# A change to a kernel

A Trainium2 kernel in Tile. Each change is traced through the code before it is run; then its result is given, and at the end why.

## The inputs

From the reference program:

~~~python
D_MODEL = 2048
BATCH = 1
SEQ = 512
DEPTH = 1
HEAD_DIM = 64
A_HEADS = 8
A_WIDTH = A_HEADS * HEAD_DIM
DILATED_PAIRS = ((128, 1), (512, 4), (2048, 16))
B_WIDTH = 512
CONV_WIDTH = 31
C_Q_HEADS = 16
C_KV_HEADS = 2
C_WIDTH = C_Q_HEADS * HEAD_DIM
C_WINDOW = 128
MIX_WIDTH = A_WIDTH + B_WIDTH + C_WIDTH
IN_WIDTHS = (A_WIDTH, A_WIDTH, A_WIDTH,
             B_WIDTH, B_WIDTH,
             C_WIDTH, C_KV_HEADS * HEAD_DIM, C_KV_HEADS * HEAD_DIM)
IN_WIDTH = sum(IN_WIDTHS)
D_FF = -(-(8 * D_MODEL) // (3 * 256)) * 256
BLOCK = 128
EPS = 1e-6
kernel_name = "hybrid_dilated_conformer_swa_sink_block"
_drawn_inputs = setup_inputs
def setup_inputs(seed: int = 0) -> dict:
    key = jax.random.key(seed)
    ks = jax.random.split(key, 17)
    f32 = jnp.float32
    nrm = lambda k, shp: jax.random.normal(k, shp, dtype=f32)
    return {
        "x": nrm(ks[0], (BATCH, SEQ, D_MODEL)),
        "norm1_g": 1.0 + 0.02 * nrm(ks[1], (DEPTH, D_MODEL)),
        "w_in": nrm(ks[2], (DEPTH, D_MODEL, IN_WIDTH)) * D_MODEL ** -0.5,
        "a_q_g": 1.0 + 0.02 * nrm(ks[3], (DEPTH, HEAD_DIM)),
        "a_k_g": 1.0 + 0.02 * nrm(ks[4], (DEPTH, HEAD_DIM)),
        "conv_w": nrm(ks[5], (DEPTH, CONV_WIDTH, B_WIDTH)) * CONV_WIDTH ** -0.5,
        "conv_b": 0.02 * nrm(ks[6], (DEPTH, B_WIDTH)),
        "conv_ln_g": 1.0 + 0.02 * nrm(ks[7], (DEPTH, B_WIDTH)),
        "conv_ln_b": 0.02 * nrm(ks[8], (DEPTH, B_WIDTH)),
        "c_q_g": 1.0 + 0.02 * nrm(ks[9], (DEPTH, HEAD_DIM)),
        "c_k_g": 1.0 + 0.02 * nrm(ks[10], (DEPTH, HEAD_DIM)),
        "c_sinks": 0.5 * nrm(ks[11], (DEPTH, C_Q_HEADS)),
        "w_out": nrm(ks[12], (DEPTH, MIX_WIDTH, D_MODEL)) * MIX_WIDTH ** -0.5,
        "norm2_g": 1.0 + 0.02 * nrm(ks[13], (DEPTH, D_MODEL)),
        "w_gate": nrm(ks[14], (DEPTH, D_MODEL, D_FF)) * D_MODEL ** -0.5,
        "w_up": nrm(ks[15], (DEPTH, D_MODEL, D_FF)) * D_MODEL ** -0.5,
        "w_down": nrm(ks[16], (DEPTH, D_FF, D_MODEL)) * D_FF ** -0.5,
    }
def setup_inputs(seed=0):
    import zlib
    import numpy as np
    out = dict(_drawn_inputs(seed))
    spreads = {}
    factors = {'norm1_g': 6.191,
     'a_q_g': 8.0,
     'a_k_g': 8.0,
     'conv_b': 17.287,
     'conv_ln_g': 35.366,
     'conv_ln_b': 36.42,
     'c_q_g': 8.0,
     'c_k_g': 8.0,
     'c_sinks': 200.0,
     'norm2_g': 12.438}
    for name, (base, spread) in spreads.items():
        noise = np.random.default_rng([zlib.crc32(name.encode()), seed]).standard_normal(out[name].shape)
        drawn = base * np.exp(spread * noise) if base else spread * noise
        out[name] = __import__('jax').numpy.asarray(drawn.astype(out[name].dtype))
    for name, factor in factors.items():
        out[name] = (out[name] * factor).astype(out[name].dtype)
    return out
~~~

## The kernel

This version passes the check below. Parts that the changes do not touch are left out, as marked.

~~~python
from collections import defaultdict
from contextlib import ExitStack
import concourse.bass as bass
import concourse.tile as tile
from concourse import mybir
from concourse._compat import with_exitstack
from concourse.masks import make_identity
F32 = mybir.dt.float32
F32R = mybir.dt.float32r
I32 = mybir.dt.int32
AF = mybir.ActivationFunctionType
ALU = mybir.AluOpType
P = 128
T = 512
NT = T // P
D = 2048
KT = D // P
HD = 64
HALF = (slice(0, HD), slice(HD, 2 * HD))
EPS = 1e-6
BIG = -1.0e30
NF = 44
F_CHUNKS = [44]
N_IN = 30
HEAD4 = 4
TAPS = 31
NB = 4
OUT_ORDER = (list(range(16)), [n + o for n in range(6) for o in (0, 8)] + [6, 7, 14, 15])
TAPS_FROM, TAPS_FAST, TAP_TICKS = 19, 47, 1.8
TAPS_2 = 6
V_AHEAD = 2
WARM = 8
PAUSE_FROM, TAP_PAUSE = 205, 9
SQ, KW, VD, TD, EV = 3, 4, 4, 2, 1
C_TICKS = (1, 6, 2, 2, 2, 2, 4, 1, 5)
A_TICKS = (0, 7, 2, 1, 3, 1, 3, 1, 2)
# ... lines 37 to 43 stand in the diff
SUMS_AT = {1: [(-4, -3, 0, 2)], 2: [(-5, -2, 1, 5), (-3, -1, 2, 6)]}
RAW_PLAIN = "22b sb 21 22a 11 sa 12".split()
RAW_BUFS = 7
RAW_EARLY = 5
SPLIT_BUFS = 3
X_AHEAD = 8
SPLIT_AHEAD = 2
ORDER = (5, 1, 7, 6, 2, 4, 3)
TH = T // 2
NJ = KT // 2
# ... lines 54 to 60 stand in the diff
N_DOWN = N_TURNED + 8
RINGS = {"22": ("22a", "x0", "22b"), "s": ("sa", "sb", "x1"), "21": ("21", "x2"), "1": ("11", "12", "x3")}
LAID = (5, 7, 6, 4, 3, 1, 2)
C_G1, C_G2, C_CW, C_CB, C_LG, C_LB, C_QK, C_SINK, C_ALL = 0, 16, 32, 156, 160, 164, 168, 172, 188
class Ticks:
    def __init__(self):
        self.now = 0
        self.due = defaultdict(list)
    def after(self, n, fn, *args):
        self.due[self.now + n].append((fn, args))
    def tick(self):
        for fn, args in self.due.pop(self.now, []):
            fn(*args)
        self.now += 1
    def drain(self):
        while self.due:
            self.tick()
class Heads(dict):
    def __init__(self, shared):
        super().__init__()
        self.shared = shared
    def __missing__(self, key):
        return self.shared[key]
@with_exitstack
def kernel_body(ctx: ExitStack, tc: tile.TileContext, xT, wi, wo, wgu, wd, cst_in, outT):
    nc = tc.nc
    cp = ctx.enter_context(tc.tile_pool(name="consts", bufs=1))
    wp = ctx.enter_context(tc.tile_pool(name="weights", bufs=1))
    sp = ctx.enter_context(tc.tile_pool(name="slots", bufs=N_SLOTS))
    xp = ctx.enter_context(tc.tile_pool(name="wide", bufs=1))
    ctx.enter_context(tc.manual_schedule())
    psum = {}
    def open_banks(**pools):
        if "stack" in psum:
            psum.pop("stack").close()
        psum["stack"] = ctx.enter_context(ExitStack())
        for name, bufs in pools.items():
            psum[name] = psum["stack"].enter_context(
                tc.tile_pool(name=f"{name}{len(pools)}", bufs=bufs, space=bass.MemoryType.PSUM))
    psum["tiles"] = ctx.enter_context(tc.tile_pool(name="tiles", bufs=COLUMN_BANKS, space=bass.MemoryType.PSUM))
    open_banks(banks=8 - COLUMN_BANKS)
    ticks = Ticks()
    def slot(name, dt=F32, cols=T):
        return sp.tile([P, cols], dt, name=name, tag="s")
    def wide(i, name, dt=F32):
        return xp.tile([P, 2 * T], dt, name=name, tag=f"x{i}")
    def bank(name, cols=T):
        return psum["banks"].tile([P, cols], F32, name=name, tag="b")
    def column(name):
        return psum["tiles"].tile([P, T], F32, name=name, tag="c")
    units = [wi[0][:, :T], wi[0][:, T:]] + [wi[u] for u in range(1, 2 * N_IN)]
    units += [wo[2 * n + half] for half in range(2) for n in OUT_ORDER[half]]
    entries, works = [], []
    sums = defaultdict(list)
    raws, held = {}, {}
    def take(buf, key, n=1024):
        assert buf not in held
        held[buf] = key
        if buf[0] == "x":
            raws[key] = (wide(int(buf[1]), f"w{key}"), n)
        else:
            raws[key] = (wp.tile([P, 1024], F32, name=f"w{key}", tag=f"raw{buf}", bufs=1), n)
        return raws[key][0]
    def drop(key):
        for buf in [b for b, k in held.items() if k == key]:
            held.pop(buf)
        return raws.pop(key)
    for u, unit in enumerate(units):
        entries.append((RAW_PLAIN[u % RAW_BUFS], u, [unit]))
        works.append((u, True, nc.vector))
# ... lines 131 to 134 left out
    def down_group(name, n, subs):
# ... lines 136 to 138 left out
        for ks in (("21", "22"), ("11",), ("12",)):
            for i in range(many):
                for k in ks:
                    entries.append((ring(k if k[0] == "2" else "1"), key[k, i], subs[i][k]))
        for i in range(many):
            into[i] = ring("s")
        def add(i, to, a, b, last=None):
            def go():
                out = raws[key[to, i]][0] if to == a else take(into[i], key[to, i], n)
# ... lines 148 to 152 left out
        for i in range(many):
            at_sum = FIRST_SUMS_AT[i] if name == "w0" else SUMS_AT[many][i]
            for d, args in zip(at_sum, (("s", "21", "22"), ("21", "21", "11"), ("s", "s", "11", "11"),
                                        ("s", "s", "12"))):
                sums[u + d].append(add(i, *args))
        for k, last in (("s", False), ("11", False), ("21", True), ("s", False), ("12", True), ("22", True), ("s", True)):
            works.extend((key[k, i], last, None) for i in range(many))
    def down_block(n, half, first, count, tiles=1):
        return [bass.AP(tensor=wd.tensor, offset=wd.offset + (n * P * NF + half * NP + first) * P,
                        ap=[[NF * P, P], *([[P * NF * P, tiles]] if tiles > 1 else ()), [1, count * P]])]
    def set_of(g):
        return (g + 1) // 2 % 2
# ... lines 165 to 167 left out
    for g in range(G_STEPS):
        down_group(f"w{g}", 8 * P, [{f"{i + 1}{k + 1}": wide_block(g, i, k, J_SET * set_of(g) + 2 * sub)
                                     for i in range(2) for k in range(2)} for sub in range(2)])
    for t in range(N_DOWN):
        if t < N_TURNED:
            subs = [(4 * (t % 2), BY * (t // 2) + i, 2, 4) for i in range(0, BY, 2)]
# ... lines 174 to 179 left out
    at = {"entry": 0, "split": 0, "use": 0}
# ... lines 181 to 221 left out
    def sums_now():
        for fn in sums.pop(at["use"], ()):
            fn()
    def next_unit(ahead=SPLIT_AHEAD, split=split_up_to):
# ... lines 226 to 230 left out
        return splits.pop(u)
# ... lines 232 to 238 left out
    def load_first(k):
        x = slot(f"x{k}")
        nc.sync.dma_start(x, xT[k])
        xs.append(x)
# ... lines 243 to 263 left out
    def stat_rows(out, src, rhs):
        for i in range(NT):
            nc.tensor.matmul(out[:, i], src[:, i * P:(i + 1) * P], rhs, start=True, stop=True)
    def turned_rows(src, name):
        b = bank(name)
        for i in range(NT):
# ... lines 270 to 273 left out
    def spread(src4, name, b=None):
        b = bank(name) if b is None else b
        for i in range(NT):
            nc.tensor.transpose(b[:, i * P:(i + 1) * P], src4[:, i:i + 1].to_broadcast([P, P]), ident)
        return b
    def small(name, cols=NT):
        return cp.tile([P, cols], F32, name=name, tag="small", bufs=24)
# ... lines 281 to 287 left out
    nc.gpsimd.iota(di, pattern=[[-1, T]], base=3 * P, channel_multiplier=1)
    di2 = slot("di2", I32)
    nc.gpsimd.iota(di2, pattern=[[0, NT], [-1, P]], base=0, channel_multiplier=1)
    def masks():
# ... lines 292 to 299 left out
        nc.vector.scalar_tensor_tensor(mult_a, df, 0.0, mult_a, op0=ALU.is_ge, op1=ALU.mult)
        nc.vector.tensor_scalar(bias_a, mult_a, 0.0, BIG, op0=ALU.is_equal, op1=ALU.mult)
        nc.vector.tensor_copy(df, di2)
        nc.vector.tensor_scalar(bias_c, df[:, :P], 0.0, BIG, op0=ALU.is_lt, op1=ALU.mult)
        nc.vector.tensor_scalar(later_keys, df[:, :P], 0.0, None, op0=ALU.is_gt)
        nc.vector.tensor_scalar(earlier, df[:, :2 * P], 0.0, None, op0=ALU.is_lt)
        for i in range(2):
            nc.vector.scalar_tensor_tensor(gqk[:, i:i + 1], col(C_QK + 2 * i), 8.0, col(C_QK + 2 * i + 1),
                                           op0=ALU.mult, op1=ALU.mult)
        nc.vector.tensor_scalar(nsink, cst[:, C_SINK:C_SINK + 16], -1.0, None, op0=ALU.mult)
    h_hi, h_lo = [], []
    for _ in range(WARM):
# ... lines 312 to 314 left out
    def scaled(x, g, tag, k):
        if k < N_WIDE:
            both = wide(k, f"{tag}{k}", F32R)
            hi, lo = both[:, :T], both[:, T:]
        else:
            hi, lo = slot(f"{tag}h{k}", F32R), slot(f"{tag}l{k}", F32R)
        nc.scalar.activation(hi, x, AF.Copy, scale=g)
        nc.vector.scalar_tensor_tensor(lo, x, g, hi.bitcast(F32), op0=ALU.mult, op1=ALU.subtract)
# ... lines 323 to 330 left out
    def token_scale(acc, n, name, b=None):
        if b is None:
            b = turned_rows(acc, name)
        else:
            stat_rows(b[:, :, None], acc, ones)
        v, r = small(name + "v"), small(name + "r")
        nc.vector.tensor_scalar(v, b, 1.0 / n, EPS, op0=ALU.mult, op1=ALU.add)
        nc.gpsimd.tensor_tensor(r, v, nhalf[:, :NT], op=ALU.pow)
        return v, r
# ... lines 340 to 346 left out
    for k in range(KT):
# ... lines 348 to 358 left out
        hi, lo = h_hl.pop(k)
        h_hi.append(hi)
        h_lo.append(lo)
        for i in range(NT):
            s = slice(i * P, (i + 1) * P)
            mm3(g4[i], hi[:, s], lo[:, s], wh[:, o:o + T], wl[:, o:o + T], k == 0, k == KT - 1)
        o += T
    xs = None
    c64 = cp.tile([P, NT], F32, name="c64")
    r1b = slot("r1b")
    v1, r1 = token_scale(ssum, D, "n1")
    nc.vector.tensor_scalar(c64, v1, HD * EPS, None, op0=ALU.mult)
# ... lines 371 to 394 left out
    def tap(j, i):
        w = TAPS - 1 - i
        c = col(C_CW + j * TAPS + w)
        if i == 0:
            yconv[j] = slot(f"y{j}")
            nc.vector.tensor_scalar(yconv[j], hconv[j], c, col(C_CB + j), op0=ALU.mult, op1=ALU.add)
        else:
            nc.vector.scalar_tensor_tensor(yconv[j][:, i:], hconv[j][:, :T - i], c, yconv[j][:, i:],
                                           op0=ALU.mult, op1=ALU.add)
        if i == TAPS - 1:
            hconv.pop(j)
# ... lines 406 to 414 left out
    def ln_mean():
# ... lines 416 to 418 left out
        for n in ("hi", "lo"):
            nc.tensor.matmul(b, part[:, :P], ln.pop(n), start=n == "hi", stop=n == "lo")
    def ln_center():
        b = ln.pop("mu")
# ... lines 423 to 428 left out
    def ln_var():
        ln["r"] = token_scale(ln.pop("s"), 512, "lv")[1]
    def ln_out(mix):
# ... lines 432 to 434 left out
        for j in range(NB):
            nc.scalar.activation(yconv[j], yconv[j], AF.Silu, bias=col(C_LB + j), scale=col(C_LG + j))
# ... lines 437 to 439 left out
    def head_scales(b, name, then):
        raw = slot(name + "raw")
        nc.scalar.copy(raw, b)
        def flip():
            b2 = bank(name + "f")
            for i in range(NT):
# ... lines 446 to 451 left out
        def total(sq):
            v = cp.tile([P, NT, 2], F32, name=name + "v", tag="hsv", bufs=3)
            nc.vector.tensor_reduce(v.rearrange("p a b -> p (a b)"), sq.rearrange("p (a b) -> p a b", b=HD),
                                    axis=mybir.AxisListType.X, op=ALU.add)
            nc.vector.tensor_add(v, v, c64[:, :, None].to_broadcast([P, NT, 2]))
            ticks.after(1, power, v)
        def power(v):
            r = cp.tile([P, NT, 2], F32, name=name + "r", tag="hsr", bufs=4)
# ... lines 460 to 480 left out
    def do_k(box, b, name, gi):
# ... lines 482 to 485 left out
        both = []
        def widen(r):
            wide = slot(name + "wide")
            nc.scalar.copy(wide.rearrange("p (a b c) -> p a b c", a=NT, b=2),
                           r[:, :, :, None].to_broadcast([P, NT, 2, HD]))
            ticks.after(1, flip, wide)
        def flip(wide):
            b2 = bank(name + "t")
            for i in range(NT):
                nc.tensor.transpose(b2[:, i * P:(i + 1) * P], wide[:, i * P:(i + 1) * P], ident)
            ticks.after(1, scale, b2)
        def scale(b2):
            for h in range(2):
                both.append(slot(f"{name}{h}"))
                nc.vector.scalar_tensor_tensor(both[h][HALF[h]], raw[HALF[h]], gqk[HALF[h], gi:gi + 1], b2[HALF[h]],
                                               op0=ALU.mult, op1=ALU.mult)
            ticks.after(1, twin)
        def twin():
            for h in range(2):
                nc.sync.dma_start(both[h][HALF[1 - h]], both[h][HALF[h]])
            ticks.after(TD, high)
        def high():
            box["k"] = [(slot(f"{name}h{h}", F32R), slot(f"{name}l{h}", F32R)) for h in range(2)]
            for h in range(2):
                nc.scalar.copy(box["k"][h][0], both[h])
            ticks.after(1, low)
        def low():
            for h, (hi, lo) in enumerate(box["k"]):
                nc.vector.tensor_sub(lo, both[h], hi.bitcast(F32))
            if gi == 1:
                box["k0"] = [slot(f"{name}0{h}", F32R, 2 * P) for h in range(2)]
                for k0, src in zip(box["k0"], both):
                    nc.scalar.copy(k0[:, :P], src[:, :P])
                    nc.vector.tensor_sub(k0[:, P:], src[:, :P], k0[:, :P].bitcast(F32))
    def load_v(box, j):
        name = f"av{j}"
        t = slot(name + "s")
        nc.sync.dma_start(t.rearrange("p (i c) -> p i c", i=NT),
                          bass.AP(tensor=vd.tensor, offset=vd.offset + j * P, ap=[[T, P], [P * T, NT], [1, P]]))
        src = t.rearrange("p (a b c) -> p a b c", a=NT, b=2)
        def high():
            box["v"] = [slot(f"{name}{h}", F32R).rearrange("p (a b c) -> p a b c", a=NT, b=2) for h in range(2)]
# ... lines 528 to 535 left out
    def do_v(box, b, name):
        vs = slot(name + "s")
        nc.vector.tensor_mul(vs, b, r1b)
        def flip():
            b2 = bank(name + "t")
            for i in range(NT):
                nc.tensor.transpose(b2[:, i * P:(i + 1) * P], vs[:, i * P:(i + 1) * P], ident)
            ticks.after(1, high, b2.rearrange("p (a b c) -> p a b c", a=NT, b=2))
        def high(src):
            box["v"] = [slot(f"{name}{h}", F32R).rearrange("p (a b c) -> p a b c", a=NT, b=2) for h in range(2)]
            full = slot(name + "w").rearrange("p (a b c) -> p a b c", a=NT, b=2)
# ... lines 547 to 550 left out
        def low(src, full):
            for h, v in enumerate(box["v"]):
                nc.vector.tensor_sub(v[:, :, 1 - h], src[:, :, h], v[:, :, h].bitcast(F32))
            step = slot(name + "d").rearrange("p (a b c) -> p a b c", a=NT, b=2)
            nc.vector.tensor_sub(step[:, 1:], full[:, :NT - 1], src[:, 1:])
            ticks.after(1, step_high, step)
        def step_high(step):
            box["dv"] = [slot(f"{name}d{h}", F32R).rearrange("p (a b c) -> p a b c", a=NT, b=2) for h in range(2)]
# ... lines 559 to 572 left out
    class Head:
# ... lines 574 to 580 left out
        def start(self, t0):
            _, _, step, s1, sx, s2, *_ = C_TICKS if self.grouped else A_TICKS
# ... lines 583 to 604 left out
        def top(self, u):
# ... lines 606 to 618 left out
            for i, k0, n, o in reversed(self.us[u]):
                if self.grouped and i:
                    continue
                other = with_kl if self.grouped else bias_a[:, T - n:]
                nc.vector.tensor_tensor_reduce(b[:, o:o + n], b[:, o:o + n], other,
                                               op0=ALU.add, op1=ALU.max, scale=1.0, scalar=-3.0e38,
# ... lines 625 to 627 left out
            if self.grouped:
                s = slice(0, NT)
            nc.vector.scalar_tensor_tensor(nm[:, s], mx[:, s], -1.0, rq[:, s, h], op0=ALU.mult, op1=ALU.mult)
            if self.grouped:
                nc.vector.tensor_scalar(nm, nm, nsink[:, self.number:self.number + 1], None, op0=ALU.min)
        def exps(self, u):
            b, rq, h, s = self.banks.pop(u), self.box["rq"], self.h, self.tiles(u)
            e = self.es[u] = self.es[0] if self.grouped and u else slot(f"{self.name}e{u}")
            for i, k0, n, o in self.us[u]:
                to, src, acc = e[:, o:o + n], b[:, o:o + n], {}
                if self.grouped:
                    to, src = e[:, i * P:(i + 1) * P], b[:, o + n - P:o + n]
                    acc = dict(accum_out=self.den[:, i:i + 1])
                nc.scalar.activation(to, src, AF.Exp, bias=self.nm[:, i:i + 1], scale=rq[:, i, h:h + 1], **acc)
            if self.grouped and u == 1:
                nc.scalar.activation(self.mx, self.nm, AF.Exp, bias=col(C_SINK + self.number))
        def norm(self, u):
            e, den, rd, s = self.es[u], self.den, self.rd, self.tiles(u)
            for i, k0, n, o in self.us[u]:
                nc.vector.scalar_tensor_tensor(e[:, o:o + n], e[:, o:o + n], 1.0, mult_a[:, T - n:],
                                               op0=ALU.mult, op1=ALU.mult, accum_out=den[:, i:i + 1])
            nc.vector.reciprocal(rd[:, s], den[:, s])
            for i, k0, n, o in self.us[u]:
                nc.gpsimd.tensor_scalar(e[:, o:o + n], e[:, o:o + n], rd[:, i:i + 1], None, op0=ALU.mult)
# ... lines 652 to 663 left out
    def attention(box, mi):
# ... lines 665 to 668 left out
        def head(h):
            one = Head("a", box, mi, h, None)
            one.stats(cp.tile([P, 4, NT], F32, name=f"{mi}{h}d", tag="soft", bufs=2))
# ... lines 672 to 722 left out
    def grouped_attention(two):
# ... lines 724 to 727 left out
        def heads(h):
            pair = [Head("c", box, mi, h, numbers[h]) for box, mi, numbers in two]
            name, box = pair[0].name, two[0][0]
            d = cp.tile([P, 4, 2, NT], F32, name=f"{name}d2", tag="softs", bufs=2)
# ... lines 732 to 734 left out
            def norm():
                _, top, den, rd = (d[:, i].rearrange("p k i -> p (k i)") for i in range(4))
                nc.vector.tensor_add(den, den, d[:, 0].rearrange("p k i -> p (k i)"))
                nc.vector.reciprocal(rd, den)
                for k, one in enumerate(pair):
                    own = one.es[0].rearrange("p (i k) -> p i k", k=P)
                    nc.gpsimd.tensor_mul(own, own, one.rd[:, :, None].to_broadcast([P, NT, P]))
# ... lines 742 to 757 left out
            def earlier_part(part, t, p):
                out = before[part, t] = slot(f"{name}b{part}{t}", F32R)
                o = 2 * P if t == 0 else 0
                nc.gpsimd.tensor_mul(out[:, o:].rearrange("p (i k) -> p i k", k=P),
                                     p[:, o:].bitcast(F32).rearrange("p (i k) -> p i k", k=P),
                                     later_keys[:, None].to_broadcast([P, (T - o) // P, P]))
# ... lines 764 to 805 left out
    def split_mix(name):
        if name not in m_hi:
            m = mix.pop(name)
# ... lines 809 to 812 left out
    vd = tc.dram_tile([NT, P, T], F32, name="vd")
    def keep_v(i, b):
        t = slot(f"vt{i}")
        nc.scalar.activation(t, b, AF.Copy, scale=r1[:, i:i + 1])
# ... lines 817 to 834 left out
    boxes, waiting = {}, []
    for name in PROJ[HEAD4:]:
# ... lines 837 to 850 left out
        elif what == "v":
# ... lines 852 to 854 left out
        if what == "q":
            if kind == "a":
                load_v(box, int(j))
                attention(boxes.pop(j), kind + j)
                continue
            waiting.append((box, kind + j, (int(j), int(j) + 8)))
# ... lines 861 to 865 left out
    ssum2 = slot("ssum2")
# ... lines 867 to 872 left out
    ops, opening_ops = {}, {}
    x2d = {n: tc.dram_tile([P, T], F32, name=f"x2d{n}") for n in range(KT)}
    hd = {j: tc.dram_tile([P, 7 * T], F32, name=f"hd{j}") for j in range(NJ)}
    for buf in ("x1", "x3"):
        held[buf] = "ops"
    def halves(t):
        return t[:, :TH], t[:, TH:]
    def operand(q, j, src):
        if q == 5 and j < N_WIDE:
            if j % 2 == 0:
                opening_ops[j] = wide(j + 1, f"h5_{j}", F32R)
            t = ops[q, j] = opening_ops[j - j % 2][:, j % 2 * T:(j % 2 + 1) * T]
        else:
            t = ops[q, j] = slot(f"h{q}_{j}", F32R)
        hi, lo = (by_block(v) for v in halves(t))
# ... lines 888 to 890 left out
        ticks.after(1, nc.sync.dma_start, hd[j][:, LAID.index(q) * T:(LAID.index(q) + 1) * T], t.bitcast(F32))
    def by_block(v):
        return v.rearrange("p (b a c) -> p a b c", b=2, c=32)
    h2, tops = {}, {}
    def residual(n, b, half):
        if half == 0:
            t = x2[n] = xr.pop(n)
# ... lines 898 to 906 left out
    def scale_x2(n):
        t = x2.pop(n)
        h2[n], sq = slot(f"h2_{n}"), slot(f"sr{n}")
        nc.scalar.activation(h2[n], t, AF.Copy, scale=col(C_G2 + n))
        if n < KT - 1:
            nc.scalar.activation(sq if n else ssum2, t, AF.Square)
            ticks.after(1, add_x2, n, sq)
        else:
            nc.vector.tensor_add(ssum2, ssum2, h2.pop("square"))
            ticks.after(1, nc.scalar.activation, sq, t, AF.Square)
            add_x2(n, sq)
    def add_x2(n, sq):
        j = n % NJ
        eng = nc.gpsimd if n < KT - 2 else nc.vector
        if n < NJ:
            tops[j] = slot(f"ta{j}")
            (h11, h12), n1 = halves(h2[j]), tops[j][:, :TH]
            eng.tensor_sub(n1, h11, h12)
            ticks.after(1, operands, j, (1, h11), (5, n1))
        else:
            (h11, h12), (h21, h22) = halves(h2.pop(j)), halves(h2.pop(n))
            ta, tb = tops.pop(j), slot(f"tb{j}")
            n3, (n2, n4) = ta[:, TH:], halves(tb)
            eng.tensor_sub(n3, h12, h22)
            eng.tensor_sub(n2, n3, h11)
            eng.tensor_add(n4, n2, h21)
            if n < KT - 1:
                ticks.after(1, operands, j, (7, n3), (6, n2), (2, h21))
                ticks.after(2, operands, j, (4, n4), (3, h22))
            else:
                ticks.after(0, operands, j, (7, n3), (6, n2))
                ticks.after(1, eng.tensor_add, ssum2, ssum2, sq)
                ticks.after(2, operands, j, (2, h21), (4, n4), (3, h22))
        if n == NJ - 1:
            ticks.after(1, nc.vector.tensor_add, ssum2, ssum2, sq)
        elif n == KT - 2:
            h2["square"] = sq
        elif 0 < n < KT - 1:
            ticks.after(1, eng.tensor_add, ssum2, ssum2, sq)
    def operands(j, *made):
        for q, src in made:
            operand(q, j, src)
    def split_rows(k):
        for name in ROWS[k:k + 3]:
            if name in mix:
                split_mix(name)
    def first_two(half, *ns):
        two = [((bank if i else column)(f"o{half}_{n}"), *next_unit(SPLIT_AHEAD - i)) for i, n in enumerate(ns)]
        for kk in range(8):
            k = 8 * half + kk
            row = ROWS[k]
            while row not in m_hi and row not in mix:
                ticks.tick()
            split_rows(k)
            s = slice(kk * P, (kk + 1) * P)
            for b, wh, wl in two:
                mm3(b, wh[:, s], wl[:, s], m_hi[row], m_lo[row], kk == 0, kk == 7)
            ticks.tick()
        for i, n in enumerate(ns):
            residual(n, two[i][0], half)
            if half == 0:
                load_x(i + 2)
    load_x(0)
    load_x(1)
    late.append(True)
    for half in range(2):
        for i, n in enumerate(OUT_ORDER[half]):
            if i < 2:
                if i == 0:
                    first_two(half, *OUT_ORDER[half][:2])
                continue
            if half == 1 and i == 2:
                split_up_to(at["use"] + 1)
                ticks.drain()
                b = None
                open_banks(banks=4 - COLUMN_BANKS, high=2)
            b = column(f"o{half}_{n}")
            wh, wl = next_unit()
            for kk in range(8):
                k = 8 * half + kk
                row = ROWS[k]
                while row not in m_hi and row not in mix:
                    ticks.tick()
                split_rows(k)
                s = slice(kk * P, (kk + 1) * P)
                mm3(b, wh[:, s], wl[:, s], m_hi[row], m_lo[row], kk == 0, kk == 7)
                if kk % 4 == 3 or (half == 1 and n == KT - 1 and kk % 2):
                    ticks.tick()
            residual(n, b, half)
            if half == 0:
                load_x(i + 2)
                if i >= 8 and ROWS[i] in mix:
                    split_mix(ROWS[i])
        for row in ROWS[8 * half:8 * half + 8]:
            if half == 0:
                m_hi.pop(row), m_lo.pop(row)
# ... lines 1003 to 1014 stand in the diff
    flip = [1]
    def run(queue):
        for fn, *args in queue.pop(0) if queue else ():
            fn(*args)
    def later(n, fn, *args, queue=evacs):
        while len(queue) <= n:
            queue.append([])
        queue[n].append((fn, *args))
    class Block:
        def __init__(self, name, m):
            self.name = name
            self.banks = dict(zip((5, 1, 7, 6), outs if m == 0 else (outs[3], outs[1], outs[2], outs[0])))
            self.banks.update({3: self.banks[5], 4: self.banks[7], 2: self.banks[1]})
        def multiply(self, q, w, xs, first=0, last=True):
            wh, wl = w
            b = self.banks[q]
            at = [(x, slice(j * P, (j + 1) * P)) for j, x in enumerate(xs, first)]
            if q == 3 and getattr(self, "tail", False):
                terms = [(w, x[:, part], s) for w, part in ((wh, slice(0, TH)), (wh, slice(TH, T)), (wl, slice(0, TH)))
                         for x, s in at]
                for n, (lhs, rhs, s) in enumerate(terms):
                    nc.tensor.matmul(b[:, :TH], lhs[:, s], rhs, start=False, stop=n == len(terms) - 1,
                                     skip_group_check=True)
                later(0, self.done, q)
                return
            begin = first == 0 and q in (5, 1, 6, 7)
            for low in ((0, 1) if flip[0] else (1, 0)):
                for x, s in at:
                    out, lhs, rhs = (b[:, TH:], wl, x[:, :TH]) if low else (b, wh, x)
                    nc.tensor.matmul(out, lhs[:, s], rhs, start=begin, stop=last and low == flip[0] and x is xs[-1],
                                     skip_group_check=True)
                    begin = False
            flip[0] = 1 - flip[0]
            if last:
                later(0, self.done, q)
        def both(self, q, out):
            nc.vector.tensor_reduce(out, self.banks[q].rearrange("p (a b) -> p b a", a=2),
                                    axis=mybir.AxisListType.X, op=ALU.add)
        def add(self, q, out, first=None, sign=nc.vector.tensor_add):
            main, rest = halves(self.banks[q])
            sign(out, out if first is None else first, main)
            sign(out, out, rest)
    class Pair:
        def __init__(self, p):
            self.name, self.p = f"f{p}", p
        def load(self, side, d):
            t = slot(f"{self.name}{side}")
            nc.sync.dma_start(t.rearrange("p (k a x) -> p k a x", k=2, a=4),
                              bass.AP(tensor=d.tensor, offset=d.offset + self.p % 2 * P * 64,
                                      ap=[[64, P], [P * T, 2], [32 * T, 4], [1, 64]]))
            setattr(self, side, t)
        def sums1(self):
            self.ta, self.tb = slot(f"{self.name}ta"), slot(f"{self.name}tb")
            (c12, c21), (c22, c11), (n1, n3) = halves(self.l), halves(self.r), halves(self.ta)
            nc.gpsimd.tensor_sub(n1, c11, c12)
            nc.gpsimd.tensor_sub(n3, c12, c22)
        def sums2(self):
            (c12, c21), (c22, c11) = halves(self.l), halves(self.r)
            (n1, n3), (n2, n4) = halves(self.ta), halves(self.tb)
            nc.gpsimd.tensor_sub(n2, n3, c11)
            nc.gpsimd.tensor_add(n4, n2, c21)
        def piece(self, at, src):
            n = src.shape[-1] // TH
# ... lines 1078 to 1081 left out
            for k in range(n):
                q, s = LAID[at + k], slice(k * TH, (k + 1) * TH)
                t = slot(f"a{q}_{self.p}", F32R)
# ... lines 1085 to 1087 left out
                later(0, nc.sync.dma_start, od[self.p][:, (at + k) * T:(at + k + 1) * T], t.bitcast(F32),
                      queue=extras)
# ... lines 1090 to 1100 left out
    yd = {n: tc.dram_tile([2, P, T], F32, name=f"yd{n}") for n in range(0, KT, 2)}
    def load_y(t):
        if N_TURNED <= t < N_DOWN:
            for n in (t - N_TURNED, t - N_TURNED + 8):
                y[n], x2[n] = slot(f"y{n}"), slot(f"x2_{n}")
                d = yd[n - n % 2]
                nc.sync.dma_start(y[n].rearrange("p (k a x) -> p k a x", k=2, a=4),
                                  bass.AP(tensor=d.tensor, offset=d.offset + n % 2 * P * 64,
                                          ap=[[64, P], [P * T, 2], [32 * T, 4], [1, 64]]))
                nc.sync.dma_start(x2[n], x2d[n])
    class Turned:
# ... lines 1112 to 1121 left out
        def multiply(self, i, sub, w, xs):
            wh, wl = (v.rearrange("p (n j d) -> p j n d", n=4, j=2) for v in w)
            to = [b.rearrange("p (n d) -> p n d", n=4) for b in self.banks(i)]
            lows, highs = slice(TH, T), slice(0, TH)
# ... lines 1126 to 1128 left out
            for n, (h, j, x, v) in enumerate(todo):
                nc.tensor.matmul(to[h], x[:, h * P:(h + 1) * P], v[:, j], start=sub == 0 and h not in started,
                                 stop=sub == 1 and n in (len(todo) - 1, len(todo) - 1 - len(xs)))
                started.add(h)
            if sub == 1:
                later(0, self.done, ORDER[i], self.banks(i))
        def pair(self, name):
            return [slot(f"{name}{h}") for h in range(2)]
        def done(self, q, banks):
            y, name = self.y, f"Y{self.t}"
            y11, y12, y21, y22 = (y.get(k) for k in ("11", "12", "21", "22"))
            for h, b in enumerate(banks):
                if q == 5:
                    if self.first:
                        for k in ("12", "22"):
                            y.setdefault(k, []).append(slot(f"{name}_{k}{h}"))
# ... lines 1145 to 1149 left out
                elif q == 1:
                    if self.first:
                        y.setdefault("11", []).append(slot(f"{name}_11{h}"))
# ... lines 1153 to 1157 left out
                elif q == 7:
                    if self.first:
                        y.setdefault("21", []).append(slot(f"{name}_21{h}"))
# ... lines 1161 to 1164 left out
                elif q == 6:
# ... lines 1166 to 1173 left out
            if q == 6:
# ... lines 1175 to 1177 left out
                for h in range(2):
                    later(2, nc.gpsimd.tensor_sub, y22[h], y22[h], self.u[h], queue=extras)
                self.u = None
            if self.last:
                for part in {2: ("11",), 4: ("21",), 3: ("12", "22")}.get(q, ()):
                    for half in range(2):
                        n = 2 * self.turns if self.t % 2 else (0, 0, 0, 0, 0, 1, 1, 2)[self.turns]
                        later(n, self.turn, part, half, queue=extras)
                        self.turns += 1
        def turn(self, at, half):
            z = slot(f"z{self.t}_{at}{half}")
            to = z.rearrange("p (b h c) -> p b h c", b=8, h=2)
            for h in range(2):
                nc.vector.transpose(to[:, :, h], self.y[at][h][:, half * TH:(half + 1) * TH].rearrange("p (c b) -> p b c", b=8))
            n = 8 * (at[0] == "2") + 4 * (self.t % 2) + 2 * half
            later(0, nc.sync.dma_start, yd[n][int(at[1]) - 1], z, queue=extras)
            if half == 1:
                self.y.pop(at)
    class Wide(Turned):
        def __init__(self, g, before):
            self.g, self.at, self.first = g, 7 * g, g % 2 == 0
            self.t = f"w{g}"
            self.y, self.u = ({}, []) if self.first else (before.y, before.u)
            self.zd = None if self.first else [tc.dram_tile([2, P, T], F32, name=f"zd{g}_{k}") for k in range(2)]
        def done(self, q, banks):
            y, u, name = self.y, self.u, f"G{self.g}"
            if self.first:
                if q in (5, 1, 7):
                    new = y[{5: "12", 1: "11", 7: "21"}[q]] = self.pair(f"{name}_{q}")
                    for t, b in zip(new, banks):
                        (nc.vector.tensor_copy if q == 1 else nc.scalar.copy)(t, b)
                if q == 7:
                    y["22"] = self.pair(f"{name}_22")
                    for t, b, y12 in zip(y["22"], banks, y["12"]):
                        nc.vector.tensor_sub(t, b, y12)
                if q == 6:
                    u.extend(self.pair(f"{name}u"))
                    for t, b, y11 in zip(u, banks, y["11"]):
                        nc.vector.tensor_add(t, y11, b)
            else:
                for to, op in {5: (("12", nc.vector.tensor_add), ("22", nc.vector.tensor_sub)),
                               1: (("u", nc.vector.tensor_add), ("11", nc.vector.tensor_add)),
                               7: (("21", nc.vector.tensor_add), ("22", nc.vector.tensor_add)),
                               6: (("u", nc.vector.tensor_add),)}.get(q, ()):
                    for t, b in zip(u if to == "u" else y[to], banks):
                        op(t, t, b)
            if q in (2, 4, 3):
                for t, b in zip(y[{2: "11", 4: "21", 3: "12"}[q]], banks):
                    nc.vector.tensor_add(t, t, b)
            if self.first:
                return
            def shift(to, op):
                for t, v in zip(y[to], u):
                    op(t, t, v)
                if to == "12":
                    u.clear()
            if q == 6:
                shift("22", nc.gpsimd.tensor_sub)
                later(0, shift, "21", nc.gpsimd.tensor_sub, queue=extras)
                later(1, shift, "12", nc.gpsimd.tensor_add, queue=extras)
            for part in {6: ("22",), 2: ("11",), 4: ("21",), 3: ("12",)}.get(q, ()):
                later(1, self.finish, part, queue=extras)
            if q == 3:
                for k, at in enumerate(PIECES_AT):
                    one = Pair(self.g - 1 + k)
                    later(1, one.load, "r", self.zd[1], queue=extras)
                    later(4, one.load, "l", self.zd[0], queue=extras)
                    for n, piece in zip(at, (one.sums1, one.sums2, one.piece3, one.piece4, one.piece1, one.piece2)):
                        later(n, piece, queue=extras)
        def finish(self, at):
            y, half = self.y.pop(at), int(at[1]) - 1
# ... lines 1249 to 1261 stand in the diff
    class Down(Block):
        def __init__(self, t):
            super().__init__(f"d{t}", t % 2)
            self.n = t - N_TURNED
            self.tail = t == N_DOWN - 1
            pair = (self.n, self.n + 8)
            self.y1, self.y2 = [y.pop(n) for n in pair]
            for n, into in zip(pair, (self.y1, self.y2)):
                later(1, nc.gpsimd.tensor_add, into, into, x2.pop(n), queue=extras)
        def store(self, n, t, cols):
            def go():
                nc.sync.dma_start(outT[n][:, cols], t[:, cols])
            if self.tail:
                go()
            else:
                later(0, go, queue=extras)
        def done(self, q):
            one, two = slice(0, TH), slice(TH, T)
            if q == 1:
                self.u = slot(f"{self.name}u")
                self.u1, self.u2 = halves(self.u)
                self.both(1, self.u1)
            elif q == 7:
                self.add(7, self.y2[:, two])
                self.add(5, self.y2[:, two], sign=nc.vector.tensor_sub)
                if self.tail:
                    nc.vector.tensor_add(self.y1[:, two], self.y1[:, two], self.banks[5][:, TH:])
            elif q == 6:
                self.add(6, self.u2, self.u1)
                order = [(nc.gpsimd.tensor_sub, self.y2, two), (nc.gpsimd.tensor_sub, self.y2, one),
                         (nc.gpsimd.tensor_add, self.y1, two)]
                if self.tail:
                    order[:2] = order[1::-1]
                for op, t, cols in order:
                    op(t[:, cols], t[:, cols], self.u2)
                self.u = self.u1 = self.u2 = None
                self.store(self.n + 8, self.y2, two)
            elif q != 5:
                t, n, cols = {2: (self.y1, self.n, one), 4: (self.y2, self.n + 8, one), 3: (self.y1, self.n, two)}[q]
                if self.tail and q == 3:
                    nc.vector.tensor_add(t[:, cols], t[:, cols], self.banks[3][:, :TH])
                else:
                    self.add(q, t[:, cols])
                self.store(n, t, cols)
    def load_act(q, pairs):
        for j in pairs:
# ... lines 1308 to 1318 stand in the diff
        t = g - G_STEPS
        turned = 0 <= t < N_TURNED
        if t < 0:
            blk = Wide(g, blk)
        else:
            blk = (Turned if turned else Down)(t)
        for i, q in enumerate(ORDER):
            sums_now()
            run(evacs)
            for sub in range(BY // 2 if t < N_TURNED else 1):
                w = next_unit()
                if t < 0:
                    first = J_SET * set_of(g) + 2 * sub
                    blk.multiply(i, sub, w, [ops[q, j] for j in range(first, first + 2)])
                    if ticks.due:
                        ticks.tick()
                elif turned:
                    first = BY * (t // 2) + 2 * sub
# ... lines 1337 to 1354 stand in the diff
                    acts.pop((q, j))
# ... lines 1356 to 1361 stand in the diff
                    later(1 if t % 2 else 0, load_act, q2, [j], queue=extras)
                del rest[:n]
            if i == (5 if turned else 3):
                load_y(t + 1)
            run(extras)
    while evacs or extras:
        run(evacs)
        run(extras)
    ticks.drain()
def _layout(i):
    import numpy as np
    f = {k: np.asarray(v) for k, v in i.items()}
    x = f["x"][0]
    xT = np.ascontiguousarray(x.T).reshape(KT, P, T)
    w = f["w_in"][0].reshape(KT, P, -1)
    at = {"a": {"q": 0, "k": 512, "v": 1024}, "b": {"u": 1536, "g": 2048}, "c": {"k": 3584, "v": 3712}}
    tiles = []
    for name in PROJ:
        kind, what, j = name[0], name[1], int(name[2:] or 0)
        if kind + what == "cq":
            o = 2560 + HD * j
            tiles.append([*range(o, o + HD), *range(o + 8 * HD, o + 9 * HD)])
        else:
            o = at[kind][what] + P * j
            tiles.append(range(o, o + P))
    cols = np.concatenate([np.asarray(list(t)) for t in tiles])
    w = w[:, :, cols].reshape(KT, P, N_IN, P)
    head = w[:, :, :HEAD4].reshape(8, 2, P, HEAD4, P).transpose(0, 2, 1, 3, 4).reshape(8, P, 1024)
    rest = w[:, :, HEAD4:].reshape(2, 8, P, N_IN - HEAD4, P).transpose(3, 0, 2, 1, 4).reshape(-1, P, 1024)
    wi = np.concatenate([head, rest])
    rows = []
    for name in ROWS:
        kind, j = name[0], int(name[1:])
        if kind == "c":
            o = 1024 + HD * j
            rows += [*range(o, o + HD), *range(o + 8 * HD, o + 9 * HD)]
        else:
            o = (512 if kind == "b" else 0) + P * j
            rows += range(o, o + P)
    wo = f["w_out"][0][np.asarray(rows)].reshape(2, 8, P, KT, P)
    wo = np.ascontiguousarray(wo.transpose(3, 0, 2, 1, 4)).reshape(2 * KT, P, 1024)
    gu = [f[n][0].reshape(2, 8, P, NF, P).transpose(3, 0, 2, 1, 4) for n in ("w_gate", "w_up")]
    wgu = np.ascontiguousarray(np.stack(gu, axis=1)).reshape(4 * NF, P, 1024)
    wd, at = [], 0
    for n in F_CHUNKS:
        part = f["w_down"][0][at * P:(at + n) * P].reshape(n, P, KT, P)
        wd.append(part.transpose(2, 1, 0, 3).reshape(-1))
        at += n
    wd = np.concatenate(wd).reshape(NF * P, D)
    def per_channel(v, n):
        return v.reshape(n, P).T
    def per_dim(v):
        return np.tile(v, 2)[:, None]
    cst = np.concatenate([
        per_channel(f["norm1_g"][0], KT), per_channel(f["norm2_g"][0], KT),
        f["conv_w"][0].T.reshape(NB, P, TAPS).transpose(1, 0, 2).reshape(P, NB * TAPS),
        per_channel(f["conv_b"][0], NB), per_channel(f["conv_ln_g"][0], NB), per_channel(f["conv_ln_b"][0], NB),
        per_dim(f["a_q_g"][0]), per_dim(f["a_k_g"][0]), per_dim(f["c_q_g"][0]), per_dim(f["c_k_g"][0]),
        np.broadcast_to(f["c_sinks"][0], (P, 16)),
    ], axis=1)
    assert cst.shape == (P, C_ALL)
    return {"xT": xT, "wi": wi, "wo": wo, "wgu": wgu, "wd": wd, "cst": np.ascontiguousarray(cst)}
def kernel(**inputs):
    import numpy as np
# ... lines 1426 to 1429 left out
    args = [nc.dram_tensor(n, a.shape, mybir.dt.from_np(a.dtype), kind="ExternalInput").ap()
            for n, a in arrays.items()]
    out = nc.dram_tensor("out_T", (KT, P, T), F32, kind="ExternalOutput").ap()
    with tile.TileContext(nc) as tc:
        kernel_body(tc, *args, out)
    r = run_bass_kernel_spmd(nc, [arrays], core_ids=[0])
    got = r.results[0]["out_T"].reshape(D, T)
    return np.ascontiguousarray(got.T).reshape(1, T, D)
~~~

## The check

Each version is built for the chip and then run in the instruction-level simulator with its race detector on. The run must end, and the outputs must be finite and agree with the reference within bounds. A version can fail by a data race, a semaphore race, a deadlock, NaN or inf, wrong values, a read of memory that it has not written, or a refusal by the build. The simulator fills memory that was never written with NaN and refuses most reads of bytes that still belong to an earlier tile. Tile gives a tile its slot at its first write; tiles of one tag take their slots in the order in which the code first writes them, while other ready work may be reordered; a deadlock over slots is found when the kernel is built.

## Change 1, to the kernel above

~~~diff
--- before.py
+++ after.py
@@ -37,7 +37,7 @@
 PROJ = ("av0 av1 av2 av3 bu0 bg0 bu1 bg1 cv ck cq0 cq3 cq1 cq5 bu2 "
         "bg2 cq2 cq7 ak2 cq4 cq6 bu3 bg3 ak0 aq0 ak1 aq1 aq2 ak3 aq3").split()
 ROWS = "c0 c3 c1 c5 c2 c7 c4 c6 a0 a1 b2 b1 b0 b3 a2 a3".split()
-N_SLOTS = 67
+N_SLOTS = 68
 N_WIDE = 4
 COLUMN_BANKS = 2
 FIRST_SUMS_AT = [(-4, -2, 1, 5), (-2, -1, 2, 6)]
@@ -54,7 +54,9 @@
 NP = NF // 2
 G_STEPS = NP
 J_SET = NJ // 2
-PIECES_AT = ((5, 6, 2, 6, 6, 7), (6, 7, 4, 7, 8, 11))
+KEEP = (1, 7)
+LOADS = 3
+PIECES_AT = ((5, 5, 4, 5, 6, 7), (6, 6, 5, 6, 8, 11))
 BY = 4
 TURNED = 16
 N_TURNED = 2 * TURNED // BY
@@ -1003,12 +1005,13 @@
     m_hi = m_lo = r1b = mult_a = bias_a = bias_c = mask_c = later_keys = earlier = None
     n2 = {}
     outs = [(bank if i < 4 - COLUMN_BANKS else column)(f"out{i}") for i in range(4)]
-    def norm2():
+    def norm2a():
+        n2["s"] = slot("ssum2b")
+        for v, to in zip(halves(ssum2), halves(n2["s"])):
+            nc.vector.tensor_copy(by_block(to), v.rearrange("p (a b c) -> p a b c", b=2, c=32))
+    def norm2b():
         b = psum["high"].tile([P, 1024], F32, name="n2s", tag="h")
-        by_rows = slot("ssum2b")
-        for v, to in zip(halves(ssum2), halves(by_rows)):
-            nc.vector.tensor_copy(by_block(to), v.rearrange("p (a b c) -> p a b c", b=2, c=32))
-        n2["r"] = token_scale(by_rows, D, "n2", b[:, :NT])[1]
+        n2["r"] = token_scale(n2.pop("s"), D, "n2", b[:, :NT])[1]
     acts = {}
     od = {p: tc.dram_tile([P, 7 * T], F32, name=f"od{p}") for p in range(NP)}
     evacs, extras = [], []
@@ -1249,13 +1252,16 @@
             s, z = slot(f"s{self.g}_{at}"), slot(f"z{self.g}_{at}")
             gate = psum["high"].tile([P, 1024], F32, name=f"s{self.g}n{at}", tag="h")
             to = z.rearrange("p (b h c) -> p b h c", b=8, h=2)
+            args = []
             for h, t in enumerate(y):
                 both = t.rearrange("p (f m d) -> p f m d", f=2, m=2)
                 cols = slice(h * TH, (h + 1) * TH)
                 act, out = (v[:, cols].rearrange("p (f d) -> p f d", f=2) for v in (gate, s))
                 scale = n2["r"][:, 2 * half + h:2 * half + h + 1]
                 nc.scalar.activation(act, both[:, :, 0], AF.Silu, scale=scale)
-                nc.vector.scalar_tensor_tensor(out, both[:, :, 1], scale, act, op0=ALU.mult, op1=ALU.mult)
+                args.append((h, cols, act, out, scale, both[:, :, 1]))
+            for h, cols, act, out, scale, up in args:
+                nc.vector.scalar_tensor_tensor(out, up, scale, act, op0=ALU.mult, op1=ALU.mult)
                 nc.vector.transpose(to[:, :, h], s[:, cols].rearrange("p (c b) -> p b c", b=8))
             later(0, nc.sync.dma_start, self.zd[at[0] == at[1]][{"12": 0, "21": 1, "22": 0, "11": 1}[at]], z,
                   queue=extras)
@@ -1308,11 +1314,11 @@
             acts[q, j] = slot(f"a{q}_{j}", F32R)
             at = LAID.index(q)
             nc.sync.dma_start(acts[q, j].bitcast(F32), od[j][:, at * T:(at + 1) * T])
-    def load_ops(q, which):
-        for j in range(J_SET * which, J_SET * (which + 1)):
-            ops[q, j] = slot(f"h{q}_{j}", F32R)
-            at = LAID.index(q)
-            nc.sync.dma_start(ops[q, j].bitcast(F32), hd[j][:, at * T:(at + 1) * T])
+    def load_op(q, j):
+        ops[q, j] = slot(f"h{q}_{j}", F32R)
+        at = LAID.index(q)
+        nc.sync.dma_start(ops[q, j].bitcast(F32), hd[j][:, at * T:(at + 1) * T])
+    loads = []
     blk = None
     rest = [(q, j) for q in ORDER for j in range(TURNED, NP)]
     for g in range(G_STEPS + N_DOWN):
@@ -1337,18 +1343,19 @@
                     blk.multiply(i, sub, w, [acts[q, j] for j in range(first, first + 2)])
                 else:
                     blk.multiply(q, w, [acts[q, j] for j in range(TURNED, NP)])
-            if g == 0 and i == 2:
-                norm2()
+            if g == 0 and i in (2, 5):
+                (norm2a if i == 2 else norm2b)()
             if t < 0 and (g % 2 == 0 or t == -1):
                 for j in range(J_SET * set_of(g), J_SET * (set_of(g) + 1)):
-                    ops.pop((q, j))
+                    if q not in KEEP or t >= -2:
+                        ops.pop((q, j))
+                        if 0 < g and t < -1:
+                            loads.append((load_op, q, J_SET * (1 - set_of(g)) + j % J_SET))
+                    if t == -1:
+                        loads.append((load_act, q, [j % J_SET]))
                 if g == 0 and i == 0:
                     held.pop("x1"), held.pop("x3")
                     opening_ops.clear()
-                if t == -1:
-                    later(1, load_act, q, range(BY), queue=extras)
-                elif g:
-                    later(1, load_ops, q, 1 - set_of(g), queue=extras)
             elif turned and t % 2:
                 first = BY * (t // 2)
                 for j in range(first, first + BY):
@@ -1356,6 +1363,9 @@
                 first += BY
                 if first < TURNED:
                     later(1, load_act, q, range(first, first + BY), queue=extras)
+            for fn, *args in loads[:LOADS]:
+                later(1, fn, *args, queue=extras)
+            del loads[:LOADS]
             if N_TURNED - 2 <= t < N_TURNED:
                 n = 4 - (t % 2 == 0)
                 for q2, j in rest[:n]:
~~~

### Trace

1. The hunks in order.
- a. `N_SLOTS` goes from 67 to 68: one more buffer of tag "s" in pool `slots`.
- b. New constants `KEEP = (1, 7)` and `LOADS = 3`. `PIECES_AT` delays change, which moves the `Pair` pieces in `extras`.
- c. `norm2` splits into `norm2a` (slot `ssum2b`) and `norm2b` (PSUM tag "h", `n2["r"]`).
- d. `Wide.finish`: both Silu activations into `gate` come first, then the vector work.
- e. `load_ops` becomes the single-tile `load_op`, with a new list `loads`.
- f. Main loop: call times of the norm, pops of `ops`, queuing of loads.
- g. `loads` drains three per step into `extras`.

2. Hunk a, space. A slot is [128, 512] fp32, 2048 bytes per partition. Slots: 68 × 2048 = 139264. Wide: 4 × 4096 = 16384. Raw buffers without "x" names (22b, sb, 21, 22a, 11, sa, 12): 7 × 4096 = 28672. The split tiles and the constants stand in lines left out, so the total cannot be formed. The known part is 184320 bytes, against about 208 KiB usable by the Trainium skill, "SBUF — State Buffer". The growth is 2 KiB; a refusal is not shown by printed lines.

3. Hunk f, constants. NJ = 8, J_SET = 4, G_STEPS = NP = 22, t = g − 22. `set_of(g)`: g0 → 0; g1, g2 → 1; g3, g4 → 0; g19, g20 → 0; g21 → 1. ORDER gives i0..i6 = q 5, 1, 7, 6, 2, 4, 3.

4. Does every `ops[q, j]` exist when read? For q in KEEP, `q not in KEEP or t >= -2` is false until g20, so both sets written by `operand` stay resident. At g20 (t = −2) set 0 is popped and `t < -1` holds, so `load_op(q, 4 + j % 4)` is queued although set 1 of q = 1, 7 is still in `ops`. The reload rebinds the key to a fresh slot filled from `hd[j]`, the same bytes. The old tile was last read at g18. The reload is redundant but gives equal data. At g21 set 1 is popped once; no key is popped twice. At g0 non-KEEP set 0 is popped without reload, as `0 < g` fails; set 1 serves g1 and g2; g2 queues set 0 for g3.

5. Hunk g, timing of `later(1, ..., queue=extras)`. It lands at index 1; the `run(extras)` at the end of the step pops index 0; the call runs at the end of the next step and is usable two steps on.

6. Middle trip, g2 (likewise g4..g18), four loads appended at i0, i3, i4, i5, i6:
- i0: 4 queued, 3 sent, 1 left. i1: the last q5 load sent. It runs at the end of i2; needed at g3 i0.
- i3: 3 sent, 1 left. i4: 5, left 2. i5: 6, left 3. i6: 7, left 4.
- g3 i0: three q3 loads sent; g3 i1: the last one, run at the end of g3 i2, needed at g3 i6.
- q4 loads go at i5 (one) and i6 (three), run by g3 i0, needed at g3 i5.
All keys are bound in time.

7. Last trips. g20 appends four at every i, 28 in all, and sends three per step, so load number k (from 0) is sent at step ⌊k/3⌋ and runs one step later. The last load of ORDER index i is k = 4i + 3: steps 1, 2, 3, 5, 6, 7, 9, run at 2, 3, 4, 6, 7, 8, 10; needed at step 7 + i = 7..13. Each is ahead.
g21 appends 28 `load_act` calls behind them, numbers 28..55; the list never empties, so the same formula holds. The last for index i is k = 31 + 4i: sent at steps 10, 11, 13, 14, 15, 17, 18, run at 11, 12, 14, 15, 16, 18, 19; needed at g22, step 14 + i = 14..20. The smallest margin is one step (q3: run at end of 19, read at 20). The drain lines sit outside the `if` chain, so they run in turned steps too. `j % J_SET` covers 0..3, equal to the old `range(BY)`. `od[0..3]` were written after g1 and g3.

8. A late rebind for KEEP at g21? q1 reloads run by step 3, q7 by step 4, before the reads and pops at steps 8 and 9. No load recreates a popped key.

9. Hunk c. `norm2a` reads `ssum2` at g0 i2, the same point as the old copy. `norm2b` writes `n2["r"]` at g0 i5. The first read is in `finish`; `done` returns at `if self.first` for g0, so the first `finish` follows q6 of g1. `n2.pop("s")` finds its key. On tag "h", `n2s` still comes before `gate` in code order.

10. Hunk d, a bank conflict? `gate` is [P, 1024] fp32, two banks, with `cols` 0..255 and 256..511 both in its first bank. ScalarE writes both halves, then VectorE reads them. The Trainium skill, "PSUM — Partial Sum Buffer", states that two engines on one bank and quadrant collide even at disjoint columns. The new order puts all ScalarE writes before the first vector read, and Tile serialises same-bank pairs of two engines within a tensor. The vector op has one PSUM input (`act`); `up` is SBUF. `args` captures each h's views, so no value leaks between trips. `transpose` still follows its own `scalar_tensor_tensor`.

11. Hunk b, order inside `Pair`. `finish` for "12" is queued in `done(3)` with `later(1, ...)` ahead of the loads. It runs at run 1 and queues its DMA to `zd[0][0]` at index 0, run 2. `load "l"` is at run 4, after it. `load "r"` at run 1 reads `zd[1]`, parts "22" and "11": `done(2)` runs at i5, `finish` at the end of i6, its DMA at run 0 of the step holding `done(3)`; these lines are unchanged.
Pair 0: sums1 5, sums2 5, piece3 4, piece4 5, piece1 6, piece2 7. At index 4 the list holds `load "l"` of pair 0 before piece3, so `self.l` is bound. At index 5 the zip order is sums1, sums2, piece4, so `ta` and `tb` are written before piece4. piece3 ran before sums1 in the old table as well (2 against 5), so it cannot need `ta` or `tb`; it only moves later. Pair 1: piece3 at 5, after its load at 4; sums1, sums2, piece4 at 6 in that order. The bodies of piece1..piece4 are left out. If piece4 needs only `l`, `r`, `ta`, `tb`, all are written; it already shared an index with sums2 in both old rows.

12. Slot pressure, a deadlock at build? Before, operands held about one set, 28 tiles, plus reloads. KEEP holds 8 more for g0..g18, against one more slot. Offsets: at g0 and g1 the old code held both sets early; reloads are now delayed and spread, and `tb` of the pairs is allocated one step earlier while piece3 output comes later. `y` holds up to 10 tiles, `finish` two each, `Pair` four each plus pieces. An estimate of 36 + 10 + 8 + 8 + pieces stays near 68, but the split buffers and piece allocations are left out, so the peak cannot be counted. At g20 the old KEEP set-1 tiles have no reader after g18, so the redundant reloads add no lasting pressure.

13. Weighing. Indices, keys and write-before-read order close in steps 4 to 11. Space and slot peak rest on unprinted lines and show no fault in the printed ones; a deadlock over slots ranks first among the remaining risks, a space refusal second. The riskiest new access is `acts[3, j]` at g22 i6, closed by `for fn, *args in loads[:LOADS]` running it one step earlier. The forecast is a pass.

Verdict before the run: it passes the check (chance of passing: 66 in 100).

### Result

The version passed the check. It also gave the right result on a Trainium2 chip.

## Why change 1 passed

A near version deadlocked:

~~~text
DeadlockException: Deadlock detected!
Tile w('12', 'w0', 0)_5915 (needed by I-5916, InstDMACopy from kernel.py::189) is waiting for a slot of tag 'x3' of pool 'wide' (bufs=1); all of that tag's slots are held by h5_2_5284.
If the tiles on a line above must be live at the same time, raise bufs= for their tag or give some of them another tag.
  line 1443, in kernel: with tile.TileContext(nc) as tc:
~~~

From that version to this one:

~~~diff
--- before.py
+++ after.py
@@ -55,5 +55,5 @@
 G_STEPS = NP
 J_SET = NJ // 2
-KEEP = (5, 1)
+KEEP = (1, 7)
 LOADS = 3
 PIECES_AT = ((5, 5, 4, 5, 6, 7), (6, 6, 5, 6, 8, 11))
~~~

The tightest place is the choice `KEEP = (1, 7)`. A product in KEEP is not popped until g = 20, through `if q not in KEEP or t >= -2`. For q = 1 and 7 the resident operands are plain `slot(...)` tiles. For q = 5 they are not: `operand` has `if q == 5 and j < N_WIDE`, which places j = 0..3 in `wide(j + 1, f"h5_{j}")`, tags x1 and x3, one buffer each. At g = 0, i = 0, `held.pop("x1"), held.pop("x3")` hands those tags to the weight rings, and `RINGS["1"]` holds "x3".

With q = 5 outside KEEP, set 0 is last read at g0 i0, popped there, and reloaded from `hd` into slots for g3. With `KEEP = (5, 1)`, `h5_2` is read again at g3, g4, up to g20. The weight `w('12', 'w0', 0)` needs x3 during g0, and the matmuls of g3 stand behind those of g0. The message names this pair.

The rule comes from the code and the message: a tile holds its slot until its last reader, and x3 has bufs=1. The same `held.pop` line stands in the passing version, made safe by the pop of q = 5 at g0. The deadlock arises at build, so no program exists.

The trace in hindsight. The forecast was right. Steps 4, 6 and 7 closed the keys and load timing; their counts recompute. Step 4 noted that non-KEEP set 0 is popped at g0, but never tested that q = 5 lives in wide tiles released by `held.pop`, the place where the near version broke. Step 12 looked for a deadlock only in tag "s". Two details of step 12 are false. The old code held both operand sets only at g0: it popped set 0 there and reloaded it at g2, so g1 held set 1 alone. `y` holds 8 tiles; the count of 10 includes the two of `u`. The counts of the other steps hold. Steps 2, 11 (piece bodies) and 12 rested on left-out lines, step 12 on an estimate. The result settles space for 68 slots, the slot peak and the piece order.

To carry over. When a change keeps tiles alive longer by skipping a pop, look up where each kept tile was allocated, and check that no line gives its single-buffer tag to another user before the new last read.
